# Hybrid layer: SSD, gMLP and cross-attention branches, then PEER experts

A Trainium2 kernel in Tile, and a series of changes to it. Each change is traced through the code, then its result is given.

The kernel runs 1024 tokens as three blocks of 256, 512 and 256; each block passes through the generator `mixer` and then `routing`, which picks 16 experts for each of 8 heads. Weights stream through `unit`, which splits each piece into `hi` and `lo` so that `mm3` can form a product from three matmuls in PSUM. The middle block handles its experts densely: `gate_matrix` writes a gate matrix to `g_d`, and `dense` streams expert weights against it. The four token tiles of the other two blocks fetch rows of `u` and `v` with indirect DMAs in `gathered`, traced after `dense` and paced by `issue_after` edges to earlier weight units. Labels yielded by `mixer` interleave the code of the blocks, while waits come from tracked accesses to tiles and from the slots of each tag, taken in the order in which the code first writes them.

## The inputs

The reference program's inputs, by name, type and shape:

~~~text
x: float32 [1, 1024, 1024]
mem: float32 [1, 256, 1024]
ln_mix: float32 [1, 1024]
w_in: float32 [1, 1024, 8720]
conv_w: float32 [1, 4, 1536]
conv_b: float32 [1, 1536]
dt_bias: float32 [1, 16]
a_log: float32 [1, 16]
d_skip: float32 [1, 16]
ssd_norm: float32 [1, 1024]
gmlp_norm: float32 [1, 1024]
w_spatial: float32 [1, 8, 128, 128]
b_spatial: float32 [1, 8, 128]
ln_mem: float32 [1, 1024]
w_mem_kv: float32 [1, 1024, 2048]
w_branch: float32 [1, 3, 1024, 1024]
w_out: float32 [1, 1024, 1024]
ln_ffn: float32 [1, 1024]
w_peer_q: float32 [1, 1024, 2048]
peer_keys: float32 [1, 8, 2, 128, 128]
peer_u: float32 [1, 16384, 1024]
peer_v: float32 [1, 16384, 1024]
ln_final: float32 [1024]
~~~

## The kernel

This version passes the check below. Parts that the changes do not touch are left out, as marked.

~~~python
from bisect import bisect_right
from contextlib import ExitStack, nullcontext
import concourse.bass as bass
import concourse.tile as tile
from concourse import mybir
from concourse._compat import with_exitstack
F32 = mybir.dt.float32
F32R = mybir.dt.float32r
BF16 = mybir.dt.bfloat16
I32 = mybir.dt.int32
U32 = mybir.dt.uint32
AF = mybir.ActivationFunctionType
ALU = mybir.AluOpType
AX = mybir.AxisListType
P = 128
D = 1024
KD = D // P
SEQ = 1024
T = 512
TT = T // P
BLOCKS = ((0, 256), (256, 512), (768, 256))
DENSE = 1
ROW0 = (0, 128, 768, 896)
EPS = 1e-6
NEG = -3.0e38
H_SSD = 16
HD = 64
NXBC = 12
MEM = 256
H_XA = 4
HEADS = 8
TOPK = 16
SLOTS = HEADS * TOPK
NI = 128
GRP = 6
GCH = 4
NDP = 22
STG = 32
AHEAD = 8
NG = 7
POOL_G = 3
LAG = 2
RATE_ROUTING, RATE_MIXER = (1.0, 0.3), (1.5, 0.5)
RATE_LAST = 0.5
ACT_SPILL = 56
FILL_ROUTING = (2, 3)
NQ_GATHER = 4
QUADS_GAP = 8
GATE_SPILL = 2
LO_MIXER, LO_DENSE = 0.34, 0.3
FA_XBC, FA_U, FA_Q, FA_G = 0, 12, 20, 28
FB_Z, FB_V = 0, 2
PK_LN_MIX, PK_GMLP, PK_LN_MEM, PK_CONVB, PK_CONVW, PK_SSD, PK_FFN = 0, 8, 16, 24, 36, 84, 92
RW_DTB, RW_ALOG, RW_DSK = 0, 16, 32
@with_exitstack
def layer_kernel(ctx, tc, a, out_d):
    nc = tc.nc
    const = ctx.enter_context(tc.tile_pool(name="const", bufs=1))
    gat = ctx.enter_context(tc.tile_pool(name="gat", bufs=1))
    wts = ctx.enter_context(tc.tile_pool(name="wts", bufs=3))
    actp = ctx.enter_context(tc.tile_pool(name="actp", bufs=4))
    sml = ctx.enter_context(tc.tile_pool(name="sml", bufs=2))
    psum = ctx.enter_context(tc.tile_pool(name="psum", bufs=4, space=bass.MemoryType.PSUM))
    drm = ctx.enter_context(tc.tile_pool(name="drm", bufs=1, space=bass.MemoryType.DRAM))
    mix = ExitStack()
    big = mix.enter_context(tc.tile_pool(name="big", bufs=2))
    tmp = mix.enter_context(tc.tile_pool(name="tmp", bufs=4))
    x_d = a["x"]
    def mm_ps():
        return psum.tile([P, 512], F32, tag="mm", name="mm_ps")
    def tp_ps():
        return psum.tile([P, 512], F32, tag="tp", name="tp_ps", bufs=2)
    def a16(dt=F32):
        return actp.tile([P, 4096], dt, tag="t16", name="a16")
    def b16(dt=F32):
        return big.tile([P, 4096], dt, tag="t16", name="b16")
    def t2(dt=F32):
        return tmp.tile([P, 512], dt, tag="t2", name="t2")
    def d2(dp, dt=F32):
        return dp.tile([P, T], dt, tag="d2", name="d2", bufs=NDP)
    def junk():
        return tmp.tile([P, D], BF16, tag="t2", name="junk")
    def col(v, n):
        return v[:, n:n + 1]
    ident = const.tile([P, P], F32, name="ident")
    nc.vector.memset(ident, 0.0)
    nc.gpsimd.affine_select(out=ident, in_=ident, pattern=[[-1, P]], compare_op=ALU.not_equal,
                            fill=1.0, base=0, channel_multiplier=1)
    identb = const.tile([P, P], BF16, name="identb")
    nc.vector.tensor_copy(identb, ident)
    ones = const.tile([P, P], F32, name="ones")
    nc.vector.memset(ones, 1.0)
    triu = const.tile([P, P], F32, name="triu")
    nc.gpsimd.affine_select(out=triu, in_=ones, pattern=[[1, P]], compare_op=ALU.is_ge,
                            fill=0.0, base=0, channel_multiplier=-1)
    maskb = const.tile([P, P], BF16, name="maskb")
    iota = const.tile([P, P], F32, name="iota")
    nc.vector.memset(iota, 0.0)
    nc.gpsimd.affine_select(out=iota, in_=iota, pattern=[[1, P]], compare_op=ALU.is_ge,
                            fill=-1.0e30, base=0, channel_multiplier=-1)
    nc.vector.tensor_copy(maskb, iota)
    nc.gpsimd.iota(iota, pattern=[[1, P]], base=0, channel_multiplier=0,
                   allow_small_or_imprecise_dtypes=True)
    iota4 = const.tile([P, 16, 4], BF16, name="iota4")
    nc.gpsimd.iota(iota4, pattern=[[1, 16], [0, 4]], base=0, channel_multiplier=0,
                   allow_small_or_imprecise_dtypes=True)
    pk = const.tile([P, 100], F32, name="pk")
    nc.sync.dma_start(pk, a["packed"])
    rows = const.tile([P, 48], F32, name="rows")
    nc.sync.dma_start(rows, a["rows"].to_broadcast([P, 48]))
    a_neg = const.tile([P, 16], F32, name="a_neg")
    nc.scalar.activation(a_neg, rows[:, RW_ALOG:RW_ALOG + 16], AF.Exp)
    nc.vector.tensor_scalar(a_neg, a_neg, -1.0, None, op0=ALU.mult)
    carry = const.tile([P, NXBC, 3], F32, name="carry")
    prev = const.tile([P, D], F32, name="prev")
    x2_d = drm.tile([SEQ, D], F32, name="x2_d")
    xn_d = drm.tile([T, D], F32, name="xn_d")
    kv_d = drm.tile([P, 4096], F32, name="kv_d")
    NSP = ACT_SPILL
    act_d = drm.tile([NSP, P, T], F32, name="act_d")
    gate_d = [drm.tile([3 * KD, P, n], F32, name=f"gate_d{t}") for t, n in BLOCKS]
    g_d = drm.tile([T // STG, P, NI * STG], F32, name="g_d")
    def rstd_of(ss, n, tg=""):
        v = sml.tile([P, n], F32, tag="rs_v" + tg, name="rs_v")
        nc.vector.tensor_scalar(v, ss, 1.0 / D, EPS, op0=ALU.mult, op1=ALU.add)
        s = sml.tile([P, n], F32, tag="rs_s" + tg, name="rs_s")
        nc.scalar.activation(s, v, AF.Sqrt)
        r = sml.tile([P, n], F32, tag="rs_r" + tg, name="rs_r")
        nc.vector.reciprocal(r, s)
        nc.vector.tensor_tensor(r, r, v, op=ALU.mult)
        nc.vector.tensor_tensor(s, s, r, op=ALU.add)
        nc.vector.tensor_scalar(s, s, 0.5, None, op0=ALU.mult)
        nc.vector.reciprocal(r, s)
        return r
    def sumsq(dst, src, junk):
        nc.scalar.activation(junk, src, AF.Square, accum_out=dst)
    def split(hi, lo, src, eng=None):
        return (nc.scalar.copy(hi, src),
                (eng or nc.vector).tensor_tensor(lo, src, hi.bitcast(F32), op=ALU.subtract))
    marks, rate = [], [0.0]
    lo_dve, share = [0], [0.0]
    in_mix = [True]
    def unit(src, n=D, k=KD):
        prio = tc.cur_priority
        if in_mix[0] and len(marks) % 4 == 3:
            raw = tmp.tile([P, D], F32, tag="raw4", name="raw", bufs=1)
        else:
            raw = wts.tile([P, D], F32, tag="raw", name="raw")
        dst = raw[:, :n]
        if len(src.shape) == 3:
            dst = dst.rearrange("p (k c) -> p k c", k=src.shape[1])
        nc.sync.dma_start(dst, src)
        hi = wts.tile([P, D], F32R, tag="whi", name="whi")
        lo = wts.tile([P, D], F32R, tag="wlo", name="wlo")
        share[0] += lo_dve[0]
        on_dve = share[0] >= 1
        share[0] -= on_dve
        first, second = split(hi[:, :n], lo[:, :n], raw[:, :n], nc.vector if on_dve else nc.gpsimd)
        marks.append((prio, first, marks[-1][2] if on_dve and marks else second, rate[0]))
        return (hi[:, :n].rearrange("p (k c) -> p k c", k=k), lo[:, :n].rearrange("p (k c) -> p k c", k=k))
    def mm3(ps, l_hi, l_lo, r_hi, r_lo, start, stop):
        nc.tensor.matmul(ps, lhsT=l_hi, rhs=r_hi, start=start, stop=False)
        nc.tensor.matmul(ps, lhsT=l_hi, rhs=r_lo, start=False, stop=False)
        nc.tensor.matmul(ps, lhsT=l_lo, rhs=r_hi, start=False, stop=stop)
    def feat(src, act, ps=None):
        hi, lo = unit(src)
        if ps is None:
            ps = mm_ps()[:, :act[0].shape[-1]]
        for k in range(KD):
            mm3(ps, hi[:, k, :], lo[:, k, :], act[0][:, k, :], act[1][:, k, :], k == 0, k == KD - 1)
        return ps
    def tok(src, act):
        nt = act[0].shape[-1] // P
        pss = [mm_ps() for _ in range(nt)]
        for kk in range(4):
            hi, lo = unit(src[kk], k=2)
            for t in range(nt):
                for j in range(2):
                    k = kk * 2 + j
                    s = slice(t * P, (t + 1) * P)
                    mm3(pss[t], act[0][:, k, s], act[1][:, k, s], hi[:, j, :], lo[:, j, :],
                        k == 0, k == KD - 1)
        return pss
    def act_tiles(n=T, of=a16):
        if n <= T // 2:
            t = of(F32R)
            return tuple(t[:, j * KD * n:(j + 1) * KD * n].rearrange("p (k t) -> p k t", k=KD) for j in range(2))
        return (a16(F32R).rearrange("p (k t) -> p k t", k=KD), a16(F32R).rearrange("p (k t) -> p k t", k=KD))
    def transposed(dst, src, t):
        ts = slice(t * P, (t + 1) * P)
        for k4 in range(2):
            ps = tp_ps()
            for j in range(4):
                k = k4 * 4 + j
                nc.tensor.transpose(ps[:, j * P:(j + 1) * P], src[:, k * P:(k + 1) * P], ident)
            split(dst[0][:, k4 * 4:k4 * 4 + 4, ts], dst[1][:, k4 * 4:k4 * 4 + 4, ts],
                  ps.rearrange("p (j t) -> p j t", j=4))
    def mem_norm():
        m_tok = b16().rearrange("p (t d) -> p t d", t=4)
        nc.sync.dma_start(m_tok[:, 0:2, :], a["mem"].rearrange("(t p) d -> p t d", p=P))
        ss = sml.tile([P, 2], F32, tag="ssm", name="ss")
        for t in range(2):
            sumsq(col(ss, t), m_tok[:, t, :], m_tok[:, 2 + t, :])
        r = rstd_of(ss, 2)
        for t in range(2):
            nc.vector.tensor_scalar(m_tok[:, t, :], m_tok[:, t, :], col(r, t), None, op0=ALU.mult)
        mT = a16(F32R)
        hi = mT[:, 0:2048].rearrange("p (k m) -> p k m", k=KD)
        lo = mT[:, 2048:4096].rearrange("p (k m) -> p k m", k=KD)
        for k in range(KD):
            ps = tp_ps()
            for t in range(2):
                nc.tensor.transpose(ps[:, t * P:(t + 1) * P], m_tok[:, t, k * P:(k + 1) * P], ident)
            g = col(pk, PK_LN_MEM + k)
            nc.scalar.activation(hi[:, k, :], ps[:, 0:256], AF.Copy, scale=g)
            nc.vector.scalar_tensor_tensor(lo[:, k, :], ps[:, 0:256], g, hi[:, k, :].bitcast(F32),
                                           op0=ALU.mult, op1=ALU.subtract)
        return hi, lo
    def mem_kv(mT):
        for f in range(8):
            ps = feat(a["kv_a"][f], mT)
            kv = t2()
            nc.scalar.copy(kv[:, 0:256], ps)
            nc.sync.dma_start(kv_d[:, f * 256:(f + 1) * 256], kv[:, 0:256])
        for c in range(2):
            pss = tok(a["kv_b"][c], mT)
            for t in range(2):
                o = 2048 + t * 1024 + c * 512
                kv = t2()
                nc.scalar.copy(kv, pss[t])
                nc.sync.dma_start(kv_d[:, o:o + 512], kv)
    def x_norm(b):
        t0, T = BLOCKS[b]
        TT = T // P
        x_sb = b16()[:, :TT * D].rearrange("p (t d) -> p t d", t=TT)
        ss = sml.tile([P, TT], F32, tag="ssx", name="ss")
        for t in range(TT):
            nc.sync.dma_start(x_sb[:, t, :], x_d[t0 + t * P:t0 + (t + 1) * P, :])
            sumsq(col(ss, t), x_sb[:, t, :], junk())
        r = rstd_of(ss, TT)
        for t in range(TT):
            nc.vector.tensor_scalar(x_sb[:, t, :], x_sb[:, t, :], col(r, t), None, op0=ALU.mult)
        return x_sb
    def x_turn(x_sb, gains):
        TT = x_sb.shape[1]
        hT = act_tiles(TT * P)
        for k in range(KD):
            ps = tp_ps()
            for t in range(TT):
                nc.tensor.transpose(ps[:, t * P:(t + 1) * P], x_sb[:, t, k * P:(k + 1) * P], ident)
            g = col(pk, gains + k)
            nc.scalar.activation(hT[0][:, k, :], ps[:, :TT * P], AF.Copy, scale=g)
            nc.vector.scalar_tensor_tensor(hT[1][:, k, :], ps[:, :TT * P], g, hT[0][:, k, :].bitcast(F32),
                                           op0=ALU.mult, op1=ALU.subtract)
        return hT
    def conv_tile(b, f, hT, dst, turned):
        T = hT[0].shape[-1]
# ... lines 258 to 281 left out
    def sigmoid_gate(sg, hT, n, f):
        nc.scalar.activation(sg, feat(a["win_a"][FA_G + n * 8 + f], hT), AF.Sigmoid)
    def mixer(b, hT, lmt=None):
        t0, T = BLOCKS[b]
        TT = T // P
        NS = 16 * TT
        def tT():
            return t2()[:, :T]
# ... lines 290 to 300 left out
        def s64():
            o = (tok0 + TT * 256 if compact else 3072) + NS * nsm[0]
            nsm[0] += 1
            return bc[:, o:o + NS].rearrange("p (c h) -> p c h", c=TT)
# ... lines 305 to 357 left out
        for f in (5, 6, 7):
            conv_tile(b, f, hT, None, xy[:, :, f * P:(f + 1) * P])
            yield "conv"
        def gate(n, f):
            sg = tT()
            if b > 0:
                nc.sync.dma_start(sg, gate_d[b][n * KD + f])
            else:
                sigmoid_gate(sg, hT, n, f)
            return sg
# ... lines 368 to 388 left out
        def chunk_b(c):
# ... lines 390 to 403 left out
            for g in range(2):
# ... lines 405 to 412 left out
                if not first:
# ... lines 414 to 418 left out
                    nc.vector.tensor_tensor(xy[:, c, gs], xy[:, c, gs], y1, op=ALU.add)
                if not last:
                    st = mm_ps()
                    nc.tensor.matmul(st, lhsT=btok[:, c, g * P:(g + 1) * P], rhs=xdec[:, gs], start=True, stop=True)
                    if first:
                        nc.scalar.copy(prev[:, gs], st)
                    else:
                        pv = prev[:, gs].rearrange("p (h d) -> p h d", h=8)
                        nc.vector.tensor_tensor(pv, pv, cdec[:, c, gh, None].to_broadcast([P, 8, HD]), op=ALU.mult)
                        nc.vector.tensor_tensor(prev[:, gs], prev[:, gs], st, op=ALU.add)
        chunk_a(0)
        for c in range(TT):
            if c + 1 < TT:
                chunk_a(c + 1)
            yield "chunk"
            chunk_b(c)
        for j in range(2):
            yield "gap"
            pss = tok(a["win_b"][FB_Z + j], hT)
            for t in range(TT):
# ... lines 439 to 442 left out
        ss = sml.tile([P, TT], F32, tag="ss", name="ss")
# ... lines 444 to 446 left out
        for t in range(TT):
            nc.vector.tensor_scalar(xy[:, t, :], xy[:, t, :], col(r, t), None, op0=ALU.mult)
        vg = (main[:, 2048:] if compact else b16()[:, :TT * D]).rearrange("p (t d) -> p t d", t=TT)
        ss2 = sml.tile([P, 2, TT], F32, tag="ss2", name="ss2")
        for j in range(2):
            pss = tok(a["win_b"][FB_V + j], hT)
            for t in range(TT):
                vs = vg[:, t, j * 512:(j + 1) * 512]
                nc.scalar.activation(vs, pss[t], AF.Gelu_apprx_tanh)
                sumsq(ss2[:, j, t:t + 1], vs, junk()[:, 0:512])
        yield "gap"
        yT = x_turn(xy, PK_SSD)
        merged = (main if compact else b16())[:, :KD * T].rearrange("p (k t) -> p k t", k=KD)
        def branch(n, yT):
            for f in range(KD):
                if f % 2:
                    yield "gap"
                sg = gate(n, f)
                pp = feat(a["br_a"][n * 8 + f], yT)
                if n == 0:
                    nc.vector.tensor_tensor(merged[:, f, :], sg, pp, op=ALU.mult)
                else:
                    nc.vector.tensor_tensor(sg, sg, pp, op=ALU.mult)
                    nc.gpsimd.tensor_tensor(merged[:, f, :], merged[:, f, :], sg, op=ALU.add)
        yield from branch(0, yT)
        ss = sml.tile([P, TT], F32, tag="ss", name="ss")
        nc.vector.tensor_tensor(ss, ss2[:, 0, :], ss2[:, 1, :], op=ALU.add)
        r = rstd_of(ss, TT)
        for t in range(TT):
            nc.vector.tensor_scalar(vg[:, t, :], vg[:, t, :], col(r, t), None, op0=ALU.mult)
        yield "gap"
        yT = act_tiles(T)
        def gated(g):
            up = feat(a["win_a"][FA_U + g], hT)
            ug = tT()
            nc.scalar.activation(ug, up, AF.Gelu_apprx_tanh)
            return ug
        def spatial(g):
            wsp = sml.tile([P, P], F32, tag="w128", name="wsp", bufs=4)
            nc.sync.dma_start(wsp, a["w_spT"][g])
            nc.gpsimd.affine_select(out=wsp, in_=wsp, pattern=[[1, P]], compare_op=ALU.is_ge,
                                    fill=0.0, base=0, channel_multiplier=-1)
            return wsp
        ug_next, wsp_next = gated(0), spatial(0)
        for g in range(8):
            if g % 2:
                yield "gap"
            ug, wsp = ug_next, wsp_next
            if g < 7:
                ug_next, wsp_next = gated(g + 1), spatial(g + 1)
            mp = tp_ps()[:, :T]
            for c in range(TT):
                nc.tensor.matmul(mp[:, c * P:(c + 1) * P], lhsT=vg[:, c, g * P:(g + 1) * P], rhs=wsp,
                                 start=True, stop=True)
            bs = sml.tile([P, P], F32, tag="w128", name="bs", bufs=4)
            nc.sync.dma_start(bs, a["b_spatial"][g:g + 1, :].to_broadcast([P, P]))
            m1 = tT()
            nc.vector.scalar_tensor_tensor(m1.rearrange("p (c t) -> p c t", c=TT), mp.rearrange("p (c t) -> p c t", c=TT),
                                           col(pk, PK_GMLP + g), bs[:, None, :].to_broadcast([P, TT, P]),
                                           op0=ALU.mult, op1=ALU.add)
            nc.gpsimd.tensor_tensor(m1, m1, ug, op=ALU.mult)
            split(yT[0][:, g, :], yT[1][:, g, :], m1)
        yield from branch(1, yT)
        kv = b16()
        nc.sync.dma_start(kv, kv_d)
        kT = kv[:, 0:2048].rearrange("p (f m) -> p f m", f=8)
        vm = kv[:, 2048:4096].rearrange("p (t d) -> p t d", t=2)
        yT = act_tiles(T)
        def query(h):
            qs = []
            for j in range(2):
                qp = feat(a["win_a"][FA_Q + 2 * h + j], hT)
                qt = tT()
                nc.scalar.activation(qt, qp, AF.Copy, scale=1.0 / 16.0)
                qs.append(qt)
            return qs
        def attend(h, qs):
            prs = []
            for t2_ in range(TT // 2):
# ... lines 526 to 531 left out
                mx = sml.tile([P, 2], F32, tag="mx", name="mx")
                nc.vector.tensor_reduce(mx, sp, axis=AX.X, op=ALU.max, negate=True)
                pr = t2().rearrange("p (u m) -> p u m", u=2)
                sm = sml.tile([P, 2], F32, tag="sm", name="sm")
# ... lines 536 to 556 left out
        def values(h, pTs):
            for f in range(2):
                op = mm_ps()[:, :T]
                for j in range(2):
                    nc.tensor.matmul(op, lhsT=vm[:, j, h * 256 + f * P:h * 256 + (f + 1) * P], rhs=pTs[j],
                                     start=(j == 0), stop=(j == 1))
                split(yT[0][:, 2 * h + f, :], yT[1][:, 2 * h + f, :], op)
# ... lines 564 to 581 left out
        ss2 = sml.tile([P, 2, TT], F32, tag="ss2", name="ss2")
# ... lines 583 to 588 left out
        ss = sml.tile([P, TT], F32, tag="ss", name="ss")
# ... lines 590 to 613 left out
    def routing(xnT, rt, gt, eid=None, ij=None, beside=lambda: None):
        T = xnT[0].shape[-1]
        TT = T // P
        NK = 16 * TT
        U = 16 * NK
# ... lines 619 to 624 left out
        for h in range(HEADS):
            topv = sml.tile([P, TT, 2, 16], F32, tag="topv", name="topv")
            topi = sml.tile([P, TT, 2, 16], F32, tag="topi", name="topi")
            for i in range(2):
# ... lines 629 to 633 left out
                ky = sml.tile([P, P], F32, tag="w128", name="ky", bufs=4)
# ... lines 635 to 641 left out
                ti = sml.tile([P, TT, 16], U32, tag="ti", name="ti")
                for t in range(TT):
# ... lines 644 to 647 left out
                    s2 = sml.tile([P, P], F32, tag="s2", name="s2")
# ... lines 649 to 659 left out
            bp = sml.tile([P, TT, 16], U32, tag="bp", name="bp")
            for t in range(TT):
# ... lines 662 to 665 left out
                c2 = sml.tile([P, 112], F32, tag="s2", name="c2")
# ... lines 667 to 670 left out
            pf = sml.tile([P, 5, NK], F32, tag="pf", name="pf", bufs=1)
            pi = sml.tile([P, 3, NK], U32, tag="pi", name="pi", bufs=1)
# ... lines 673 to 677 left out
            ab = sml.tile([P, 2, NK], BF16, tag="ab", name="ab")
            nc.vector.tensor_scalar(big_, quart, 16.0, None, op0=ALU.is_ge)
            nc.vector.scalar_tensor_tensor(t_, quart, -12.0, hi_a, op0=ALU.add, op1=ALU.subtract)
            nc.vector.tensor_tensor(t_, t_, big_, op=ALU.mult)
            nc.vector.tensor_tensor(ab[:, 0, :], t_, hi_a, op=ALU.add)
            nc.vector.scalar_tensor_tensor(hi_a, hi_a, 4.0, quart, op0=ALU.mult, op1=ALU.subtract)
            nc.vector.scalar_tensor_tensor(hi_a, hi_a, 4.0, big_, op0=ALU.mult, op1=ALU.mult)
            nc.vector.tensor_tensor(ab[:, 1, :], low, hi_a, op=ALU.add)
            for i in range(2):
                o1 = ohb[:, i * U:(i + 1) * U]
                o2 = ohb[:, (2 + i) * U:(3 + i) * U]
                nc.vector.tensor_tensor(o1.rearrange("p (a r c) -> p a r c", a=16, c=4),
                                        ab[:, i, :].rearrange("p (r c) -> p r c", c=4)[:, None].to_broadcast([P, 16, NK // 4, 4]),
                                        iota4[:, 0:16, None, :].to_broadcast([P, 16, NK // 4, 4]), op=ALU.is_equal)
                nc.gpsimd.tensor_tensor(o2.rearrange("p (a t k) -> p a t k", a=16, t=TT),
                                        o1.rearrange("p (a t k) -> p a t k", a=16, t=TT),
                                        topi[:, :, i, :].rearrange("p t a -> p a t")[:, :, :, None].to_broadcast([P, 16, TT, 16]),
                                        op=ALU.mult)
                with nc.allow_low_precision(reason="one of the 16 is an integer below 128, the others are 0"):
                    nc.vector.tensor_reduce(ij[i][:, :, h * 16:(h + 1) * 16],
                                            o2.rearrange("p (a t k) -> p t k a", a=16, t=TT), axis=AX.X, op=ALU.add)
            beside()
            hs = slice(h * 16, (h + 1) * 16)
            if eid is not None:
                nc.vector.scalar_tensor_tensor(eid[:, :, hs], ij[0][:, :, hs], 128.0, ij[1][:, :, hs],
                                               op0=ALU.mult, op1=ALU.add)
            gh = gt[:, :, hs]
            mx = sml.tile([P, 2, TT], F32, tag="gm", name="gm")
            nc.vector.tensor_copy(mx[:, 0, :], gh[:, :, 0])
            nc.vector.tensor_tensor(gh, gh, mx[:, 0, :, None].to_broadcast([P, TT, 16]), op=ALU.subtract)
            nc.scalar.activation(gh, gh, AF.Exp)
            nc.vector.tensor_reduce(mx[:, 1, :], gh, axis=AX.X, op=ALU.add)
# ... lines 710 to 712 left out
    def final_rows(tt, acc):
        rs = slice(ROW0[tt], ROW0[tt] + P)
        row = gat.tile([P, D], F32, tag="held", name="row", bufs=1)
        out = gat.tile([P, D], F32, tag=f"g4{NG - 1}", name="fin", bufs=1)
        ss = sml.tile([P, 1], F32, tag="ssg", name="ssf", bufs=1)
        sumsq(ss, acc, out)
        r = rstd_of(ss, 1, "g")
        nc.sync.dma_start(row, a["ln_final"].to_broadcast([P, D]))
        nc.vector.scalar_tensor_tensor(out, acc, r, row, op0=ALU.mult, op1=ALU.mult)
        nc.sync.dma_start(out_d[rs, :], out)
    def held(src):
        stage = gat.tile([P, D], F32, tag="held", name="stage", bufs=1)
        nc.sync.dma_start(stage, src)
        ps = psum.tile([P, D], F32, tag="row", name="row_ps", bufs=1)
        nc.scalar.copy(ps, stage)
        return ps
    def gathered(tt, eid, gt, pace, slots):
        def rows_of(table, k, half):
            n = tt * SLOTS + (half * SLOTS + k) / 2
            m0, m1 = pace(n), pace(n, LAG)
            if m0:
                tc.cur_priority = m0[0]
            g = gat.tile([P, D], F32, tag=f"g4{k % slots(n)}", name="g4", bufs=1)
            with (tc.issue_after(m0[2].ins) if m0 else nullcontext()):
                nc.gpsimd.indirect_dma_start(out=g, out_offset=None, in_=a[table],
                                             in_offset=bass.IndirectOffsetOnAxis(ap=eid[:, k:k + 1], axis=0))
            if m0:
                tc.cur_priority = m1[0]
            return g, m1
        xn = held(xn_d[tt * P:(tt + 1) * P, :])
        w = gat.tile([P, SLOTS], F32, tag="dots", name="dots", bufs=2)
        for k in range(SLOTS):
            g, m1 = rows_of("u", k, 0)
            nc.vector.scalar_tensor_tensor(g, g, 1.0, xn, op0=ALU.mult, op1=ALU.mult, accum_out=col(w, k))
        with (tc.issue_after(m1[1].ins) if m1 else nullcontext()):
            nc.scalar.activation(w, w, AF.Gelu_apprx_tanh)
        nc.vector.tensor_tensor(w, w, gt, op=ALU.mult)
        acc = held(x2_d[ROW0[tt]:ROW0[tt] + P, :])
        for k in range(SLOTS):
            g, _ = rows_of("v", k, 1)
            nc.vector.scalar_tensor_tensor(acc, g, col(w, k), acc, op0=ALU.mult, op1=ALU.add)
        final_rows(tt, acc)
    def gate_matrix(ij, gt):
        nq = [0]
        for t in range(TT):
            tp = tp_ps()
            wide = gat.tile([P, D], F32, tag=f"g4{NG - 1}", name="wide", bufs=1)[:, 0:2 * P].rearrange("p (n s) -> p n s", n=2)
            nc.vector.tensor_copy(wide, ij[:, :, t, :])
            for n, v in enumerate((wide[:, 1, :], gt[:, t, :], wide[:, 0, :])):
                nc.tensor.transpose(tp[:, n * P:(n + 1) * P], v, ident)
            tr = sml.tile([P, P], F32, tag="tr", name="tr", bufs=2)
            nc.scalar.copy(tr, tp[:, P:2 * P])
            for s in range(P // STG):
                stage = b16().rearrange("p (i t) -> p i t", t=STG)
                for q in range(STG // 4):
                    m0 = s * STG + q * 4
                    quad = gat.tile([P, D], F32, tag=f"g4{NQ_GATHER + nq[0] % (NG - NQ_GATHER)}", name="quad", bufs=1)
                    nq[0] += 1
                    quad = quad.rearrange("p (n t i) -> p n t i", n=2, t=4)
                    for n in (1, 0):
                        nc.vector.tensor_tensor(quad[:, n], iota[:, None, :].to_broadcast([P, 4, P]),
                                                tp[:, 2 * n * P + m0:2 * n * P + m0 + 4, None].to_broadcast([P, 4, P]),
                                                op=ALU.is_equal)
                    oj, oi = quad[:, 0], quad[:, 1]
                    nc.gpsimd.tensor_tensor(oi[:, 0:POOL_G], oi[:, 0:POOL_G],
                                            tr[:, m0:m0 + POOL_G, None].to_broadcast([P, POOL_G, P]), op=ALU.mult)
                    for u in range(POOL_G, 4):
                        nc.scalar.activation(oi[:, u], oi[:, u], AF.Copy, scale=tr[:, m0 + u:m0 + u + 1])
                    ps = mm_ps()
                    for u in range(4):
                        nc.tensor.matmul(ps[:, u * P:(u + 1) * P], lhsT=oj[:, u, :], rhs=oi[:, u, :],
                                         start=True, stop=True)
                    nc.scalar.copy(stage[:, :, q * 4:q * 4 + 4].rearrange("p i t -> p t i"),
                                   ps.rearrange("p (t i) -> p t i", t=4))
                    if q == STG // 4 - 1:
                        nc.sync.dma_start(g_d[t * (P // STG) + s], stage.rearrange("p i t -> p (i t)"))
                    yield
    def dense(b, xnT, dp, acts):
        NQ = T // STG
        gb = a16()[:, 0:2 * GCH * T].rearrange("p (n q c) -> p n q c", n=2, q=NQ)
        acc = a16().rearrange("p (t d) -> p t d", t=TT)
        nc.sync.dma_start(acc, x2_d[b:b + T, :].rearrange("(t p) d -> p t d", p=P))
        ss2 = sml.tile([P, 2, TT], F32, tag="ssd", name="ss2", bufs=1)
        made, weighed, loaded = [len(acts)], [0], [0]
        ws = {}
        def more():
            if made[0] < NI:
                i = made[0]
                if i in spilled:
                    act = d2(dp)
                    nc.sync.dma_start(act, act_d[spilled[i]])
                    acts.append(act)
                else:
                    acts.append(dense_act(i, xnT, dp))
                made[0] += 1
        def load_g():
            g = loaded[0]
            if g < NI // GCH:
                nc.sync.dma_start(gb[:, g % 2], g_d[:, :, g * GCH * STG:(g + 1) * GCH * STG].rearrange("q p c -> p q c"))
                loaded[0] += 1
# ... lines 813 to 830 left out
        for i0 in range(0, NI, GRP):
            n = min(GRP, NI - i0)
            for half in range(2):
                pss = [mm_ps() for _ in range(TT)]
                for pr in range(n // 2):
                    more()
                    if half == 0 and pr == 0:
                        weigh()
                        weigh()
                    i = i0 + pr * 2
                    vh, vl = unit(a["v_b"][i // 2, half], k=2)
                    for j in range(2):
                        hi, lo = ws[i + j]
                        for t in range(TT):
                            s = slice(t * P, (t + 1) * P)
                            mm3(pss[t], hi[:, s], lo[:, s], vh[:, j, :], vl[:, j, :], i + j == i0, i + j == i0 + n - 1)
                    if half == 1 and pr < n // 2 - 1:
                        weigh()
                        weigh()
                for t in range(TT):
                    dst = acc[:, t, half * 512:(half + 1) * 512]
                    nc.vector.tensor_tensor(dst, dst, pss[t], op=ALU.add)
                    if i0 + n == NI:
                        sumsq(ss2[:, half, t:t + 1], dst, d2(dp))
        row = wts.tile([P, D], F32, tag="raw", name="row")
        nc.sync.dma_start(row, a["ln_final"].to_broadcast([P, D]))
        ss = sml.tile([P, TT], F32, tag="ss", name="ss")
# ... lines 858 to 862 left out
    def dense_act(i, xnT, dp, act=None, ps=None):
        ps = feat(a["uT_a"][i], xnT, ps or tp_ps())
        act = d2(dp) if act is None else act
        nc.scalar.activation(act, ps, AF.Gelu_apprx_tanh)
        return act
    eid = gat.tile([P, TT, SLOTS], I32, tag="eid", name="eid", bufs=1)
    gate = gat.tile([P, TT, SLOTS], F32, tag="gate", name="gate", bufs=1)
    ij_dense = gat.tile([P, 2, TT, SLOTS], BF16, tag="ijd", name="ij_dense", bufs=1)
    gate_dense = gat.tile([P, TT, SLOTS], F32, tag="gated", name="gate_dense", bufs=1)
    def until(m, label):
        while next(m) != label:
            pass
    spilled = {AHEAD + (n * (NI - AHEAD)) // NSP: n for n in range(NSP)}
    todo = [(i, n) for i, n in spilled.items()]
    held_xT = []
    def fill(count, dp=None):
        for _ in range(count):
            if todo:
                i, n = todo.pop(0)
                act = d2(dp) if dp else tmp.tile([P, T], F32, tag="sp", name="sp", bufs=2)
                nc.sync.dma_start(act_d[n], dense_act(i, held_xT[0], None, act, mm_ps()))
    mT = mem_norm()
    x_sb = x_norm(0)
    mem_kv(mT)
    now = mixer(0, x_turn(x_sb, PK_LN_MIX))
    for b in range(1, len(BLOCKS)):
        until(now, "attended")
        x_sb = x_norm(b)
        until(now, "normed")
        hT = x_turn(x_sb, PK_LN_MIX)
        early = [(n, f) for n in (1, 2, 0) for f in range(KD)]
        shared = []
        nxt = mixer(b, hT, shared)
        for _ in range(4):
            until(nxt, "conv")
        xnT = next(now)
        if b - 1 == DENSE:
            held_xT.append(xnT)
        def spill(count):
            for _ in range(count):
                n, f = early.pop(0)
                T = hT[0].shape[-1]
                sgt = t2()[:, :T]
                sigmoid_gate(sgt, hT, n, f)
                nc.sync.dma_start(gate_d[b][n * KD + f], sgt)
        def beside():
            until(nxt, "conv")
            spill(GATE_SPILL)
            if held_xT:
                fill(FILL_ROUTING[0])
        rate[0] = RATE_ROUTING[b - 1]
        shared.append(b16())
        if b - 1 == DENSE:
            routing(xnT, shared[0], gate_dense, ij=[ij_dense[:, n] for n in range(2)], beside=beside)
        else:
            routing(xnT, shared[0][:, 0:2048], gate[:, 0:2], eid[:, 0:2], beside=beside)
        lo_dve[0] = LO_MIXER if b == 1 else 0
        rate[0] = RATE_MIXER[b - 1]
        now = nxt
        chunks = hT[0].shape[-1] // P
        for _ in range(chunks):
            until(nxt, "chunk")
            spill(KD // chunks)
    m_gate = len(marks)
    quads = gate_matrix(ij_dense, gate_dense)
    gates_done = False
    for label in now:
        if label == "gap":
            for _ in range(QUADS_GAP):
                if next(quads, 0) == 0:
                    gates_done = True
            if gates_done:
                fill(1)
        elif label == "attended":
            for _ in quads:
                pass
        elif not isinstance(label, str):
            xnT = label
    m_gathers = len(marks)
    rate[0] = RATE_LAST
    routing(xnT, b16()[:, 0:2048], gate[:, 2:4], eid[:, 2:4], beside=lambda: fill(FILL_ROUTING[1]))
    mix.close()
    in_mix[0] = False
    dp = ctx.enter_context(tc.tile_pool(name="dp", bufs=1, reuse_waits="tile"))
    fill(len(todo), dp)
    acts = [dense_act(i, held_xT[0], dp, None, mm_ps()) for i in range(AHEAD)]
    rate[0] = 0
    m_dense = len(marks)
    lo_dve[0] = LO_DENSE
    dense(BLOCKS[DENSE][0], held_xT[0], dp, acts)
    m_last = len(marks)
    units = marks[m_dense:m_last]
    at = [n for n, m in enumerate(marks) if m[3] > 0]
    early_units = [marks[n] for n in at]
    due, total = [], 0.0
    for m in early_units:
        due.append(total)
        total += m[3]
    n1 = int(total)
    def pace(n, lag=0):
        if n < n1:
            return early_units[bisect_right(due, min(n + lag * .5, due[-1])) - 1]
        return units[min(int((n - n1) * len(units) / (TT * SLOTS - n1)) + lag, len(units) - 1)]
    def slots(n):
        shared = n < n1 and m_gate <= at[bisect_right(due, n) - 1] < m_gathers
        return NQ_GATHER if shared else NG
    for t in range(TT):
        gathered(t, eid[:, t], gate[:, t], pace, slots)
_OUTS = [((1, 1024, 1024), 'float32')]
def kernel(**inputs):
    import numpy as _np
    import concourse.bacc as _bacc
    import concourse.tile as _tile
    from concourse import mybir as _mybir
    from concourse.bass_utils import run_bass_kernel_spmd as _run
    i = {k: _np.asarray(v) for k, v in inputs.items()}
    def cols(v):
        return v.reshape(-1, P).T
    def by_feature(w):
        n = w.shape[1] // P
        return w.reshape(KD, P, n, P).transpose(2, 1, 0, 3).reshape(n, P, D)
    def by_rows(w):
        n = w.shape[1] // 512
        return w.reshape(4, 2, P, n, 512).transpose(3, 0, 2, 1, 4).reshape(n, 4, P, D)
    w_in, kv = i["w_in"][0], i["w_mem_kv"][0]
    cw = i["conv_w"][0].reshape(4, NXBC, P).transpose(2, 1, 0).reshape(P, NXBC * 4)
    lay = {
        "x": i["x"][0],
        "mem": i["mem"][0],
        "win_a": by_feature(_np.concatenate([w_in[:, 1024:2560], w_in[:, 2576:3600], w_in[:, 4624:8720]], axis=1)),
        "win_b": by_rows(_np.concatenate([w_in[:, 0:1024], w_in[:, 3600:4624]], axis=1)),
        "w_dt": w_in[:, 2560:2576].reshape(KD, P, 16).transpose(1, 0, 2).reshape(P, KD * 16),
        "kv_a": by_feature(kv[:, :D]),
        "kv_b": by_rows(kv[:, D:]),
        "br_a": by_feature(i["w_branch"][0].transpose(1, 0, 2).reshape(D, 3 * D)),
        "out_b": by_rows(i["w_out"][0]),
        "pq_a": by_feature(i["w_peer_q"][0]),
        "uT_a": by_feature(i["peer_u"][0].T),
        "v_b": i["peer_v"][0].reshape(64, 2, P, 2, 512).transpose(0, 3, 2, 1, 4).reshape(64, 2, P, D),
        "u": i["peer_u"][0],
        "v": i["peer_v"][0],
        "w_spT": i["w_spatial"][0].transpose(0, 2, 1),
        "b_spatial": i["b_spatial"][0],
        "keysT": i["peer_keys"][0].reshape(16, P, P).transpose(0, 2, 1),
        "packed": _np.concatenate([cols(i["ln_mix"][0]), cols(i["gmlp_norm"][0]), cols(i["ln_mem"][0]),
                                   cols(i["conv_b"][0]), cw,
                                   cols(i["ssd_norm"][0]), cols(i["ln_ffn"][0])], axis=1),
        "rows": _np.concatenate([i["dt_bias"][0], i["a_log"][0], i["d_skip"][0]])[None, :],
        "ln_ffn": i["ln_ffn"],
        "ln_final": i["ln_final"][None, :],
    }
    nc = _bacc.Bacc("TRN2", target_bir_lowering=False, num_devices=1)
    arrays, args = {}, {}
    for name, v in lay.items():
        v = _np.ascontiguousarray(v)
        arrays[f"in_{name}_dram"] = v
        args[name] = nc.dram_tensor(f"in_{name}_dram", v.shape, _mybir.dt.from_np(v.dtype), kind="ExternalInput").ap()
    outs = []
    for n, (shape, dtype) in enumerate(_OUTS):
        dt = _mybir.dt.from_np(_np.dtype(dtype))
        outs.append(nc.dram_tensor(f"out_{n}_dram", shape, dt, kind="ExternalOutput").ap())
    with _tile.TileContext(nc, schedule_with_timeline_sim=True) as tc:
        layer_kernel(tc, args, outs[0][0])
    r = _run(nc, [arrays], core_ids=[0])
    return r.results[0]["out_0_dram"]
~~~

## The check

Each version is built for the chip and then run in the instruction-level simulator with its race detector on. The run must end, and the outputs must be finite and agree with the reference within bounds. A version can fail by a data race (a PSUM bank conflict among them), a semaphore race, a deadlock, NaN or inf, wrong values, a read of memory that it has not written, or a refusal by the build. The simulator fills memory that was never written with NaN and refuses most reads of bytes that still belong to an earlier tile. Tile gives a tile its slot at its first write; tiles of one tag take their slots in the order in which the code first writes them, while other ready work may be reordered; a deadlock over slots is found when the kernel is built.

## Change 1, to the kernel above

~~~diff
--- before.py
+++ after.py
@@ -155,7 +155,12 @@
         share[0] += lo_dve[0]
         on_dve = share[0] >= 1
         share[0] -= on_dve
-        first, second = split(hi[:, :n], lo[:, :n], raw[:, :n], nc.vector if on_dve else nc.gpsimd)
+        if on_dve or n < D:
+            first, second = split(hi[:, :n], lo[:, :n], raw[:, :n], nc.vector if on_dve else nc.gpsimd)
+        else:
+            first = nc.scalar.copy(hi, raw)
+            for h in (slice(0, n // 2), slice(n // 2, n)):
+                second = nc.gpsimd.tensor_tensor(lo[:, h], raw[:, h], hi[:, h].bitcast(F32), op=ALU.subtract)
         marks.append((prio, first, marks[-1][2] if on_dve and marks else second, rate[0]))
         return (hi[:, :n].rearrange("p (k c) -> p k c", k=k), lo[:, :n].rearrange("p (k c) -> p k c", k=k))
     def mm3(ps, l_hi, l_lo, r_hi, r_lo, start, stop):
~~~

When `n` equals `D` and the unit is not on the Vector engine, `unit` now computes `lo` with two half-width GpSimd subtractions after one copy into `hi`. Two things are to be checked: whether the two halves together write every column of `lo` that `mm3` reads, and whether the `second` kept in `marks` is an instruction after which `rows_of` may order its gather.

For a unit with `n` equal to `D`, 1024 columns, the DMA fills all of `raw`, and `first = nc.scalar.copy(hi, raw)` fills all of `hi`. The loop's slices are columns 0 to 511 and 512 to 1023; each subtraction reads those columns of `raw` and `hi` and writes the same columns of `lo`. `feat` reads `lo` in eight pieces of 128 columns, and `tok` and `dense` in two of 512, so the two writes cover every operand of `mm3`. Each matmul waits for the tracked write of the half it reads.

`second` is rebound in the loop and ends as the upper half's subtraction, a GpSimd instruction. `rows_of` hands it over as `m0[2].ins` around `nc.gpsimd.indirect_dma_start`, so both ends of the edge are on one engine. A unit on the Vector engine stores `marks[-1][2]`, and `lo_dve` starts at 0, so that chain begins at a GpSimd instruction too. The subtraction reads only `raw` and `hi`, never a gathered row, and every gather is traced after `dense`, so the edge runs back to earlier code and closes no circle.

Verdict: it passes the check.

Result: the version passed the check.

## Change 2, on top of change 1

~~~diff
--- before.py
+++ after.py
@@ -731,9 +731,11 @@
         ps = psum.tile([P, D], F32, tag="row", name="row_ps", bufs=1)
         nc.scalar.copy(ps, stage)
         return ps
-    def gathered(tt, eid, gt, pace, slots):
+    def gathered(tt, eid, gt):
+        def slot(k, half):
+            return tt * SLOTS + (half * SLOTS + k) / 2
         def rows_of(table, k, half):
-            n = tt * SLOTS + (half * SLOTS + k) / 2
+            n = slot(k, half)
             m0, m1 = pace(n), pace(n, LAG)
             if m0:
                 tc.cur_priority = m0[0]
@@ -744,9 +746,11 @@
             if m0:
                 tc.cur_priority = m1[0]
             return g, m1
+        yield slot(0, 0)
         xn = held(xn_d[tt * P:(tt + 1) * P, :])
         w = gat.tile([P, SLOTS], F32, tag="dots", name="dots", bufs=2)
         for k in range(SLOTS):
+            yield slot(k, 0)
             g, m1 = rows_of("u", k, 0)
             nc.vector.scalar_tensor_tensor(g, g, 1.0, xn, op0=ALU.mult, op1=ALU.mult, accum_out=col(w, k))
         with (tc.issue_after(m1[1].ins) if m1 else nullcontext()):
@@ -754,6 +758,7 @@
         nc.vector.tensor_tensor(w, w, gt, op=ALU.mult)
         acc = held(x2_d[ROW0[tt]:ROW0[tt] + P, :])
         for k in range(SLOTS):
+            yield slot(k, 1)
             g, _ = rows_of("v", k, 1)
             nc.vector.scalar_tensor_tensor(acc, g, col(w, k), acc, op0=ALU.mult, op1=ALU.add)
         final_rows(tt, acc)
@@ -886,6 +891,31 @@
                 i, n = todo.pop(0)
                 act = d2(dp) if dp else tmp.tile([P, T], F32, tag="sp", name="sp", bufs=2)
                 nc.sync.dma_start(act_d[n], dense_act(i, held_xT[0], None, act, mm_ps()))
+    due, early_units, units = [0.0], [], []
+    def pace(n, lag=0):
+        if n < due[-1]:
+            return early_units[bisect_right(due, min(n + lag * .5, due[-2])) - 1]
+        n0 = due[-1]
+        return units[min(int((n - n0) * len(units) / (TT * SLOTS - n0)) + lag, len(units) - 1)]
+    def slots(n):
+        return NQ_GATHER if due[-1] > n >= n_gate[0] else NG
+    def all_gathers():
+        for t in range(TT):
+            yield from gathered(t, eid[:, t], gate[:, t])
+    gathers, n_next, n_gate = all_gathers(), [0], [TT * SLOTS]
+    seen = [0]
+    def queue_gathers(last=False):
+        for m in marks[seen[0]:]:
+            if m[3] > 0:
+                early_units.append(m)
+                due.append(due[-1] + m[3])
+        seen[0] = len(marks)
+        if last:
+            units.extend(marks[m_dense:m_last])
+        prio = tc.cur_priority
+        while n_next[0] is not None and (last or n_next[0] < due[-1] - 1):
+            n_next[0] = next(gathers, None)
+        tc.cur_priority = prio
     mT = mem_norm()
     x_sb = x_norm(0)
     mem_kv(mT)
@@ -943,7 +973,6 @@
                 pass
         elif not isinstance(label, str):
             xnT = label
-    m_gathers = len(marks)
     rate[0] = RATE_LAST
     routing(xnT, b16()[:, 0:2048], gate[:, 2:4], eid[:, 2:4], beside=lambda: fill(FILL_ROUTING[1]))
     mix.close()
@@ -956,23 +985,7 @@
     lo_dve[0] = LO_DENSE
     dense(BLOCKS[DENSE][0], held_xT[0], dp, acts)
     m_last = len(marks)
-    units = marks[m_dense:m_last]
-    at = [n for n, m in enumerate(marks) if m[3] > 0]
-    early_units = [marks[n] for n in at]
-    due, total = [], 0.0
-    for m in early_units:
-        due.append(total)
-        total += m[3]
-    n1 = int(total)
-    def pace(n, lag=0):
-        if n < n1:
-            return early_units[bisect_right(due, min(n + lag * .5, due[-1])) - 1]
-        return units[min(int((n - n1) * len(units) / (TT * SLOTS - n1)) + lag, len(units) - 1)]
-    def slots(n):
-        shared = n < n1 and m_gate <= at[bisect_right(due, n) - 1] < m_gathers
-        return NQ_GATHER if shared else NG
-    for t in range(TT):
-        gathered(t, eid[:, t], gate[:, t], pace, slots)
+    queue_gathers(last=True)
 _OUTS = [((1, 1024, 1024), 'float32')]
 def kernel(**inputs):
     import numpy as _np
~~~

The change turns `gathered` into a generator, drained by one `queue_gathers(last=True)` after `dense`, with `pace` and `slots` rewritten around a running `due`. Two things are to be checked: whether `pace` finds a valid entry of `early_units` or `units` for every slot, and whether the `g4` tags that `slots` picks with `n_gate[0]` at `TT * SLOTS` can be shared with `quad` without a cyclic wait.

`due` starts as `[0.0]` and gains one running sum per unit with `m[3] > 0`, so it is one longer than `early_units` and rises strictly. For `n < due[-1]` the search key is at most `due[-2]`, which keeps the index between 0 and `len(early_units) - 1`. Otherwise `n0 <= n <= 511.5`, so the divisor `TT * SLOTS - n0` is positive, and `min` caps the index at the last of `units`. That list is filled from `marks[m_dense:m_last]` before the first `next`, and with `last` true the loop drains all four token tiles.

`n_gate[0]` is 512, so `n >= n_gate[0]` never holds and every gather takes one of seven tags. `quad` and `wide` use the last three, and all of them are traced before the drain, so gathers wait for quads. The reverse cannot occur: each `g` is local to `gathered` and is consumed by the `scalar_tensor_tensor` traced right after it. The `issue_after` edges lead to units already traced, so every wait points back in the code.

Verdict: it passes the check.

Result: the version passed the check.

## Change 3, to the kernel above

~~~diff
--- before.py
+++ after.py
@@ -40,8 +40,8 @@
 NG = 7
 POOL_G = 3
 LAG = 2
-RATE_ROUTING, RATE_MIXER = (1.0, 0.3), (1.5, 0.5)
-RATE_LAST = 0.5
+RATE_ROUTING, RATE_MIXER = (0.7, 0.3), (1.3, 0.45)
+RATE_LAST = 0.4
 ACT_SPILL = 56
 FILL_ROUTING = (2, 3)
 NQ_GATHER = 4
~~~

The change lowers four of the five rates that spread the early gathers over weight units, so `n1` and the unit paired with each gather shift. Two things are to be checked: whether the `g4` tags chosen by `slots` still let gathers and `quad` tiles obtain slots without a cyclic wait, and whether the `issue_after` edges from `pace` agree with the order the gathers' data and buffers require.

All five rates stay above zero, so `at` and `early_units` select the same marks; only the spacing in `due` and the value of `n1` shrink. `slots` answers 4 or 7, which decides whether a gather uses the tags 4 to 6 that `quad` and `wide` share. Every quad is traced in or before the `for label in now` loop, and every gather after `dense`. With either answer a gather takes its slot behind the quads of that tag, and a quad never queues behind a gather.

Each edge from `rows_of` leads to `m0[2].ins`, the GpSimd subtraction of a unit traced earlier. That subtraction needs `raw` and `hi`; `g` is local to `gathered`, so no unit can wait on it. The edge only sets an earliest point: the read of `eid[:, k:k + 1]` still waits for the tracked write in `routing`, whichever unit is paired. The indices hold as well: below `n1` the key is capped at `due[-1]`, and above it the divisor `TT * SLOTS - n1` is positive because `n` stays below 512.

Verdict: it passes the check.

Result: the version passed the check.

## Change 4, on top of change 2

~~~diff
--- before.py
+++ after.py
@@ -958,7 +958,8 @@
         for _ in range(chunks):
             until(nxt, "chunk")
             spill(KD // chunks)
-    m_gate = len(marks)
+    queue_gathers()
+    n_gate[0] = n_next[0]
     quads = gate_matrix(ij_dense, gate_dense)
     gates_done = False
     for label in now:
@@ -973,6 +974,7 @@
                 pass
         elif not isinstance(label, str):
             xnT = label
+    m_gathers = len(marks)
     rate[0] = RATE_LAST
     routing(xnT, b16()[:, 0:2048], gate[:, 2:4], eid[:, 2:4], beside=lambda: fill(FILL_ROUTING[1]))
     mix.close()
~~~

The change calls `queue_gathers()` before `gate_matrix`, sets `n_gate[0]` from `n_next[0]`, and records `m_gathers` before the last `routing`. Two things are to be checked: whether the gathers and `quad` tiles that share `g4` tags can take their slots in code order without a cyclic wait, and whether the gathers emitted early stay within the `eid` columns already written by `routing`.

In code order come the gathers of `queue_gathers()`, then `wide` and the quads, then the remaining gathers after `dense`. In the first group `n_gate[0]` is 512, so `slots` gives 7 and the tags 4 to 6 are used ahead of the quads. One resume traces `rows_of` and its `scalar_tensor_tensor` together, and the next pause lies before another `rows_of`; every `g4` tile traced so far thus has its reader traced too. Those readers need earlier units, `eid`, `gate` and held rows, nothing from the quads. In the last group, slots from `n_gate[0]` up to `due[-1]` use four tags the quads never touch, and the others queue behind the quads. Every wait points back.

The first group stops at `due[-1] - 1`. A full pass of mixer weights in `lay` is 101 units, at most 151.5 even at 1.5. With 16 `pq_a` units at 1.0, four at 1.5, 57 at 0.3 and 8 at 0.5 the sum is at most 194.6, below 256. Only tiles 0 and 1 are read, and `eid[:, 0:2]` was written in iteration `b` = 1. `slots` tests `due[-1]` and `n_gate[0]`, so `m_gathers` does not enter the choice.

Verdict: it passes the check.

Result: the version passed the check.
